# A change to a kernel

A Trainium2 kernel in Tile for eight cores. Each change is traced through the code before it is run; then its result is given, and at the end why.

## The inputs

From the reference program:

~~~python
D_MODEL = 1024
BATCH = 1
SEQ = 1024
DEPTH = 2
N_META = 16
BLOCK = 128
WINDOW = 128
A_HEADS = 8
A_KV_HEADS = 2
A_HEAD_DIM = 64
A_WIDTH = A_HEADS * A_HEAD_DIM
B_HEADS = 8
B_NOPE_DIM = 64
B_ROPE_DIM = 32
B_V_DIM = 64
B_WIDTH = B_HEADS * B_V_DIM
Q_LORA_RANK = 256
KV_LORA_RANK = 128
MIX_WIDTH = A_WIDTH + B_WIDTH
IN_SIZES = (A_WIDTH, A_KV_HEADS * A_HEAD_DIM, A_KV_HEADS * A_HEAD_DIM, A_WIDTH,
            Q_LORA_RANK, KV_LORA_RANK, B_ROPE_DIM, B_WIDTH)
IN_WIDTH = 2 * A_WIDTH + 2 * A_KV_HEADS * A_HEAD_DIM + Q_LORA_RANK + KV_LORA_RANK + B_ROPE_DIM + B_WIDTH
N_BUCKETS = 32
MAX_DISTANCE = 128
ROPE_THETA = 10000.0
EPS = 1e-6
kernel_name = "hymba_swa_mla_hybrid_encoder"
_drawn_inputs = setup_float32
def setup_float32(seed: int = 0) -> dict:
    key = jax.random.key(0)
    ks = jax.random.split(key, 16)
    f32 = jnp.float32
    nrm = lambda k, s, sc: jax.random.normal(k, s, f32) * sc
    gain = lambda k, s: 1.0 + 0.1 * jax.random.normal(k, s, f32)
    return {
        "x": nrm(ks[0], (BATCH, SEQ, D_MODEL), 1.0),
        "meta_tokens": nrm(ks[1], (N_META, D_MODEL), 1.0),
        "rel_bias_table": nrm(ks[2], (N_BUCKETS, A_HEADS), 0.5),
        "norm_in": gain(ks[3], (DEPTH, D_MODEL)),
        "w_in": nrm(ks[4], (DEPTH, D_MODEL, IN_WIDTH), D_MODEL ** -0.5),
        "sink_a": nrm(ks[5], (DEPTH, A_HEADS), 0.5),
        "norm_q_lat": gain(ks[6], (DEPTH, Q_LORA_RANK)),
        "w_uq": nrm(ks[7], (DEPTH, Q_LORA_RANK, B_HEADS * (B_NOPE_DIM + B_ROPE_DIM)), Q_LORA_RANK ** -0.5),
        "norm_kv_lat": gain(ks[8], (DEPTH, KV_LORA_RANK)),
        "w_ukv": nrm(ks[9], (DEPTH, KV_LORA_RANK, B_HEADS * (B_NOPE_DIM + B_V_DIM)), KV_LORA_RANK ** -0.5),
        "norm_out_a": gain(ks[10], (DEPTH, A_WIDTH)),
        "norm_out_b": gain(ks[11], (DEPTH, B_WIDTH)),
        "w_out": nrm(ks[12], (DEPTH, MIX_WIDTH, D_MODEL), MIX_WIDTH ** -0.5),
        "norm_final": gain(ks[13], (D_MODEL,)),
    }
def setup_float32(seed=0):
    import zlib
    import numpy as np
    out = dict(_drawn_inputs(seed))
    spreads = {}
    factors = {'sink_a': 8.0}
    for name, (base, spread) in spreads.items():
        noise = np.random.default_rng([zlib.crc32(name.encode()), seed]).standard_normal(out[name].shape)
        drawn = base * np.exp(spread * noise) if base else spread * noise
        out[name] = __import__('jax').numpy.asarray(drawn.astype(out[name].dtype))
    for name, factor in factors.items():
        out[name] = (out[name] * factor).astype(out[name].dtype)
    return out
def setup_inputs():
    return {k: jnp.asarray(v).astype(jnp.bfloat16) for k, v in setup_float32(0).items()}
~~~

## The kernel

This version passes the check below. Parts that the changes do not touch are left out, as marked.

~~~python
import numpy as np
import ml_dtypes
import concourse.bass as bass
from concourse import mybir
BF = mybir.dt.bfloat16
F32 = mybir.dt.float32
AF = mybir.ActivationFunctionType
OP = mybir.AluOpType
AX = mybir.AxisListType
ALL = [list(range(8))]
EPS = 1e-6
CORES = ("core_a", "core_b", "hbm")
# ... lines 13 to 47 left out
def _rope(scale):
# ... lines 49 to 56 left out
    return (np.concatenate([c, c, -s, s], 0) * scale).astype(np.float32)
def kernel(tc, ins, outs):
    nc = tc.nc
    out = outs[0]
    from contextlib import ExitStack
    with ExitStack() as ctx:
        cst = ctx.enter_context(tc.sbuf_pool(name="cst", bufs=1))
        wk = ctx.enter_context(tc.sbuf_pool(name="wk", bufs=2))
        w1 = ctx.enter_context(tc.sbuf_pool(name="w1", bufs=1))
        wop = ctx.enter_context(tc.sbuf_pool(name="wop", bufs=2))
        wcp = ctx.enter_context(tc.sbuf_pool(name="wcp", bufs=4))
        sm = ctx.enter_context(tc.sbuf_pool(name="sm", bufs=4))
        psp = ctx.enter_context(tc.psum_pool(name="psp", bufs=2))
        drp = ctx.enter_context(tc.tile_pool(name="drp", bufs=1, space=bass.MemoryType.DRAM))
        ctx.enter_context(tc.manual_schedule())
        def PS(tag):
            return psp.tile([128, 512], F32, name=tag, tag=tag)
        nc.scalar.preload_act_table_set("natural_log_exp_and_others")
        def open_layer():
# ... lines 76 to 83 stand in the diff
        KV = cst.tile([128, 10, 260], BF, name="KV")
        KA0 = cst.tile([128, 8, 130], BF, name="KA0")
        bufs0 = open_layer()
        pid_g = nc.gpsimd.partition_id()
        ident_d = nc.inline_tensor(_perms(), name="ident_c")
# ... lines 89 to 91 left out
        cid = cst.tile([128, 264], BF, name="cid")
        nc.sync.dma_start(out=cid[:], in_=ident_d[:, :])
        ident, flip, swap2 = cid[:, 0:128], cid[:, 128:256], cid[:, 256:264]
        gr = cst.tile([16, 128], BF, name="gr")
# ... lines 96 to 98 left out
        m_sb = w1.tile([2, 1024], BF, name="m_sb", tag="gate")
        nc.sync.dma_start(out=m_sb[:], in_=ins["meta_tokens"][:, :])
        wA, wB, wC, wD, wE, wO = {}, {}, {}, {}, {}, {}
        dmas = {}
        eng = nc.sync
        def load_a(l):
            w = ins["w_in"][l].rearrange("(k p) c -> p k c", p=128)
            wA[l] = cst.tile([128, 8, 448], BF, name=f"wA{l}")
            dmas["A", l] = [eng.dma_start(out=wA[l][:, 0:4, 0:416], in_=w[:, 0:4, 1280:1696]),
# ... lines 108 to 121 left out
        def after(insts, other):
            for i in insts:
                tc.add_manual_dep(i.ins, other.ins.name,
                                  mybir.DependencyInfo(mybir.DependencyClass.Sync, mybir.DependencyReason.DATA),
                                  reason="keep the DMA queues clear for an exchange")
# ... lines 127 to 131 left out
        wuq, wukv = {}, {}
# ... lines 133 to 142 left out
        for nm, r0, r1 in (("norm_q_lat", 0, 4), ("norm_kv_lat", 4, 6), ("norm_out_a", 6, 14), ("norm_out_b", 14, 22)):
# ... lines 144 to 151 left out
        for par in range(2):
# ... lines 153 to 156 left out
        ones = cst.tile([128, 128], BF, name="ones")
# ... lines 158 to 176 left out
        for gi, g0 in enumerate((0, 3, 6)):
            n = min(3, 8 - g0)
            ps = PS("nat" if gi < 2 else "ps")
            for k in range(g0, g0 + n):
                o = (k - g0) * 130
                nc.tensor.matmul(ps[:, o:o + 128], lhsT=x_sb[:, k * 128:(k + 1) * 128], rhs=ident, start=True, stop=True)
            for k in range(g0, g0 + n):
                o = (k - g0) * 130
                nc.tensor.matmul(ps[:, o + 128:o + 130], lhsT=m_sb[0:2, k * 128:(k + 1) * 128], rhs=ident[0:2, 0:2],
                                 start=True, stop=True)
            p3 = ps[:, 0:n * 130].rearrange("p (a t) -> p a t", t=130)
            nc.scalar.copy(h0[:, g0:g0 + n, :], p3)
            nc.vector.tensor_tensor(u0[:, g0:g0 + n, :], h0[:, g0:g0 + n, :], gin[:, 0, g0:g0 + n].unsqueeze(2).broadcast_to([128, n, 130]), op=OP.mult)
        for g0 in (0, 4):
            nc.scalar.activation(sq0[:, g0:g0 + 4, :], h0[:, g0:g0 + 4, :], AF.Square)
        nc.gpsimd.memset(KV[:, 0, :], 0.0)
        nc.gpsimd.memset(KV[:, 9, :], 0.0)
        KMt = cst.tile([128, 128], BF, name="KMt")
        nc.gpsimd.memset(KMt[:], 0.0)
        nc.gpsimd.memset(KMt[96:97, 0:16], 1.0)
        QM = cst.tile([128, 2, 2, 4], BF, name="QM")
        nc.gpsimd.memset(QM[:], 0.0)
        VA = cst.tile([128, 9, 128], BF, name="VA")
        kpad = [[cst.tile([128, 402], BF, name=f"kpad{kv}{par}") for par in range(2)] for kv in range(2)]
        swap_a(0)
        nc.gpsimd.memset(VA[:, 0:8, 64:128], 1.0)
        nc.gpsimd.memset(VA[:, 8, :], 0.0)
        nc.gpsimd.memset(VA[0:16, 8, 64:128], 1.0)
        for kv in range(2):
            for par in range(2):
# ... lines 207 to 213 stand in the diff
            nc.scalar.copy(gall[:], g2[:, 0:22])
            gq_ = gall[:, 0:4].rearrange("p (l k) -> p l k", l=2)
            for l in range(2):
                wuq[l] = cst.tile([128, 2, 128], BF, name=f"wuq{l}")
                wukv[l] = cst.tile([128, 128], BF, name=f"wukv{l}")
            for l in range(2):
                nc.scalar.activation(wukv[l][:], wukv_raw[:, l], AF.Copy, scale=gall[:, 4 + l:5 + l])
                for k in range(2):
                    g = gq_[:, l, k:k + 1]
                    nc.scalar.activation(wuq[l][:, k, 0:96], wuq_raw[:, l, k, :], AF.Copy, scale=g)
            for l in range(2):
                nc.vector.tensor_copy(wuq[l][:, :, 96:112], wuq[l][:, :, 80:96])
                nc.vector.tensor_copy(wuq[l][:, :, 112:128], wuq[l][:, :, 64:80])
            for part in range(2):
                nc.vector.tensor_copy(gam[:, :, part * 4:part * 4 + 4],
                                      gall[:, 6 + part * 8:14 + part * 8].rearrange("p (l k) -> p l k", l=2))
        bias = cst.tile([128, 8, 402], BF, name="bias")
        biasm = cst.tile([8, 2, 146], BF, name="biasm")
        def bias_vec():
            vec_d = drp.tile([8, NVEC], BF, name="vec_d")
            vec = w1.tile([8, NVEC], BF, name="vec", tag="P")
            for i, c0 in enumerate(range(0, NVEC, 512)):
                c1 = min(NVEC, c0 + 512)
                ps = PS("pv")
                nc.tensor.matmul(ps[0:8, 0:c1 - c0], lhsT=tab[:], rhs=oneh[:, c0:c1], start=True, stop=True)
                nc.scalar.copy(vec[:, c0:c1], ps[0:8, 0:c1 - c0])
            return vec_d, vec
        def bias_tables(vec_d, vec):
            d = [nc.sync.dma_start(out=vec_d[:], in_=vec[:])]
            vt = vec_d[:, :].tensor
            def toep(off, np_, width):
                return bass.AP(vt, off, [[1, np_], [NVEC, 8], [1, width]])
            off_prev = (pid_s == 0) * (SEG3 - SEG2) + SEG2
            off_next = (pid_s == 7) * (SEG3 - SEG2 - 256) + (SEG2 + 256)
            off_meta = (SEG2 - 143) - ((pid_s >= 1) + (pid_s >= 2)) * 128
            nc.sync.dma_start(out=bias[:, :, 16:144], in_=toep(off_prev, 128, 128))
            nc.sync.dma_start(out=bias[:, :, 144:272], in_=toep(SEG2 + 128, 128, 128))
            nc.sync.dma_start(out=bias[:, :, 272:400], in_=toep(off_next, 128, 128))
            nc.sync.dma_start(out=bias[:, :, 0:16], in_=toep(off_meta, 128, 16))
            for par in range(2):
                for i2 in range(2):
                    off = (SEG2 + 254 + (i2 * 2 + par) * NVEC) - pid_s * 2
                    nc.sync.dma_start(out=biasm[par * 4 + i2 * 2:par * 4 + i2 * 2 + 2, :, 0:144],
                                      in_=bass.AP(vt, off, [[1, 2], [4 * NVEC, 2], [1, 144]]))
            return d
        def rsq(out_ap, in_ap, scale, tmp, eps=EPS):
            nc.scalar.activation(tmp, in_ap, AF.Ln, bias=eps, scale=scale)
# ... lines 261 to 268 stand in the diff
                    nc.tensor.matmul(psC[:, j * 130:(j + 1) * 130], lhsT=wA[l][:, k, j * 128:(j + 1) * 128], rhs=u[:, k, :],
                                     start=(k == 0), stop=(k == 7))
            csq = wk.tile([128, 3, 130], BF, name="csq", tag="csq")
            nc.scalar.activation(csq[:], psC[:, 0:390].rearrange("p (a t) -> p a t", t=130), AF.Square)
            psM = PS("pa")
            for k in range(8):
                nc.tensor.matmul(psM[:, 0:130], lhsT=ones[:], rhs=sq[:, k, :], start=(k == 0), stop=(k == 7))
            r = wk.tile([128, 130], F32, name="r", tag="r")
            tmp = wk.tile([128, 130], F32, name="tmp", tag="tmp")
            rsq(r[:], psM[:, 0:130], 1.0 / 1024, tmp[:])
            ee = wk.tile([128, 130], F32, name="ee", tag="ee")
            nc.vector.tensor_scalar(ee[:], psM[:, 0:130], EPS / 1024, EPS * EPS, op0=OP.mult, op1=OP.add)
            psR = PS("pa")
            for k in range(8):
                nc.tensor.matmul(psR[:, 0:130], lhsT=wA[l][:, k, 320:448], rhs=u[:, k, :], start=(k == 0), stop=(k == 7))
            psN = PS("nat")
            nc.tensor.matmul(psN[:, 0:130], lhsT=ones[:], rhs=csq[:, 0, :], start=True, stop=False)
            nc.tensor.matmul(psN[:, 0:130], lhsT=ones[:], rhs=csq[:, 1, :], start=False, stop=True)
            nc.tensor.matmul(psN[:, 130:260], lhsT=twos[:], rhs=csq[:, 2, :], start=True, stop=True)
            csr = wk.tile([128, 130], F32, name="csr", tag="csr")
            v = w1.tile([128, 2, 130], F32, name="v", tag="v")
            f = w1.tile([128, 2, 130], F32, name="f", tag="f")
            krt = wk.tile([128, 130], F32, name="krt", tag="krt")
            kr = wk.tile([128, 130], BF, name="kr", tag="kr")
            r8 = wk.tile([128, 130], F32, name="r8", tag="r8")
            nc.vector.scalar_tensor_tensor(v[:], psN[:, 0:260].rearrange("p (a t) -> p a t", t=130), 1.0 / 256,
                                           ee[:].unsqueeze(1).broadcast_to([128, 2, 130]), op0=OP.mult, op1=OP.add)
            rsq(f[:], v[:], 1.0, v[:], eps=0.0)
            nc.vector.tensor_tensor(csr[64:128], ropek[64:128], r[64:128], op=OP.mult)
            nc.vector.tensor_tensor(krt[64:128], psR[64:128, 0:130], csr[64:128], op=OP.mult)
            nc.vector.tensor_tensor(kr[64:96], krt[64:96], krt[96:128], op=OP.add)
            mine = w1.tile([128, 3, 130], BF, name="mine", tag="mine")
            nc.vector.tensor_tensor(mine[:, 0:2], psC[:, 0:260].rearrange("p (a t) -> p a t", t=130),
                                    f[:, 0:1, :].broadcast_to([128, 2, 130]), op=OP.mult)
            sent = nc.vector.tensor_tensor(mine[:, 2], psC[:, 260:390], f[:, 1], op=OP.mult)
# ... lines 304 to 309 stand in the diff
                    nc.tensor.matmul(psK[:, j * 130:(j + 1) * 130], lhsT=wB[l][:, k, j * 128:(j + 1) * 128], rhs=u[:, k, :],
                                     start=(k == 0), stop=(k == 7))
            mine2 = w1.tile([128, 2, 130], BF, name="mine2", tag="mine2")
            nc.vector.tensor_tensor(mine2[:], psK[:, 0:260].rearrange("p (a t) -> p a t", t=130),
                                    r[:].unsqueeze(1).broadcast_to([128, 2, 130]), op=OP.mult)
            inc2 = cc.remote_dma_broadcast_einops(KV[:, 1:9], mine2[:].rearrange("p a t -> p (a t)"), remote_sem=s2,
                                                  repeat="R p f -> S p R f")
            nc.vector.tensor_scalar_mul(r8[:], r[:], 0.125)
            cc.wait_inc(s1, inc1, acquire=[G1[:], KA[64:96]])
            QA = w1.tile([128, 4, 130], BF, name="QA", tag="QA")
            for g0 in (0, 2):
                ps = PS("ps")
                for j in range(2):
                    for k in range(8):
                        nc.tensor.matmul(ps[:, j * T:(j + 1) * T], lhsT=wC[l][:, k, (g0 + j) * 128:(g0 + j + 1) * 128],
                                         rhs=u[:, k, 0:T], start=(k == 0), stop=(k == 7))
# ... lines 326 to 344 stand in the diff
                        for k in range(8):
                            nc.tensor.matmul(ps[:, j * T:(j + 1) * T], lhsT=wt[:, k, c:c + 128], rhs=u[:, k, 0:T],
# ... lines 347 to 367 stand in the diff
            grp = ((0, 3), (3, 6), (6, 8))
            def prep_k(i):
                s0, s1_ = grp[i]
                n = s1_ - s0
                ps = PS("nat")
                nc.tensor.matmul(ps[:, 0:n * 130], lhsT=wukv[l][:], rhs=G1[:, s0:s1_, 260:390], start=True, stop=True)
                nc.scalar.copy(KA[0:64, s0:s1_, :], ps[0:64, 0:n * 130].rearrange("p (a t) -> p a t", t=130))
            def prep_q(i):
                s0, s1_ = grp[i]
                n = s1_ - s0
                ps = PS("ps")
                for k in range(2):
                    nc.tensor.matmul(ps[:, 0:n * 130], lhsT=wuq[l][:, k, :], rhs=G1[:, s0:s1_, k * 130:(k + 1) * 130],
                                     start=(k == 0), stop=(k == 1))
                p3 = ps[:, 0:n * 130].rearrange("p (a t) -> p a t", t=130)
                nc.scalar.activation(QB[0:64, s0:s1_, :], p3[0:64], AF.Copy, scale=96.0 ** -0.5)
# ... lines 384 to 403 stand in the diff
            cc.wait_inc(s2, inc2, acquire=[KV[:, 1:9]])
            for kv in range(2):
                src = slice(kv * 64, kv * 64 + 64)
                for par in range(2):
                    dst = slice(par * 64, par * 64 + 64)
                    kp = kpad[kv][par]
                    nc.gpsimd.tensor_copy(kp[dst, 16:400].rearrange("p (a t) -> p a t", t=128), KV[src, bass.ds(pid_g, 3), 0:128])
                    nc.gpsimd.tensor_copy(kp[dst, 0:16].rearrange("p (a t) -> p a t", t=2), KV[src, 1:9, 128:130])
            nc.gpsimd.tensor_copy(bias[:, :, 400:401], snk_b[:, l, :].unsqueeze(2))
            vband = w1.tile([128, 400], BF, name="vband", tag="vband")
            nc.gpsimd.tensor_copy(vband[:, 16:400].rearrange("p (a t) -> p a t", t=128), KV[:, bass.ds(pid_g, 3), 130:258])
            nc.gpsimd.tensor_copy(vband[:, 0:16].rearrange("p (a t) -> p a t", t=2), KV[:, 1:9, 258:260])
            if not last:
                km = [w1.tile([128, 146], BF, name=f"km{kv}", tag=f"km{kv}") for kv in range(2)]
                vm = w1.tile([128, 144], BF, name="vm", tag="vm")
                for kv in range(2):
                    for par in range(2):
                        pr = slice(par * 64, par * 64 + 64)
                        nc.gpsimd.tensor_copy(QM[pr, kv, par, :].rearrange("p (a t) -> p a t", t=2), QA[pr, kv * 2:kv * 2 + 2, 128:130])
                        src = slice(kv * 64, kv * 64 + 64)
                        nc.gpsimd.tensor_copy(km[kv][pr, 16:144], KV[src, 1, 0:128])
                        nc.gpsimd.tensor_copy(km[kv][pr, 0:16].rearrange("p (a t) -> p a t", t=2), KV[src, 1:9, 128:130])
                nc.gpsimd.tensor_copy(vm[:, 16:144], KV[:, 1, 130:258])
                nc.gpsimd.tensor_copy(vm[:, 0:16].rearrange("p (a t) -> p a t", t=2), KV[:, 1:9, 258:260])
                nc.gpsimd.memset(km[0][:, 144:146], 0.0)
# ... lines 429 to 456 stand in the diff
                    PTs[c] = wk.tile([128, 9, 256], BF, name="PT", tag="PT")
                ps = PS("ps")
                js = range(2 * p, min(9, 2 * p + 2))
                for i, j in enumerate(js):
                    kk = KA[0:97, j, 0:128] if j < 8 else KMt[0:97, :]
                    nc.tensor.matmul(ps[:, i * 256:(i + 1) * 256], lhsT=kk, rhs=QB[0:97, 2 * c:2 * c + 2, 0:128], start=True, stop=True)
                n = len(js)
                nc.scalar.activation(PTs[c][:, js[0]:js[0] + n, :], ps[:, 0:n * 256].rearrange("p (a t) -> p a t", t=256), AF.Exp)
# ... lines 465 to 479 stand in the diff
                    n = 512 if i < 2 else 16
                    kk = KA[0:96, 4 * i:4 * i + 4, 0:128] if i < 2 else KMt[0:96, 0:16]
                    nc.tensor.matmul(ps[0:16, 0:n], lhsT=qm[0:96], rhs=kk, start=True, stop=True)
                    nc.vector.reduce_max(mxa[0:16, 8, i:i + 1], ps[0:16, 0:n], axis=AX.X)
                    yield
                nm = sm.tile([128, 2], BF, name="nm", tag="nm")
                nc.vector.tensor_reduce(nm[0:16, 0:1], mxa[0:16, 8, :], axis=AX.X, op=OP.max, negate=True)
                ps = PS("pa")
                nc.tensor.matmul(ps[:, 0:16], lhsT=nm[0:16, 0:1].broadcast_to([16, 128]), rhs=ident[0:16, 0:16], start=True, stop=True)
                lag.append(lambda ps=ps: nc.scalar.copy(qm[96:97], ps[96:97, 0:16]))
                yield
                yield
                PTq = w1.tile([128, 9, 16], BF, name="PTq", tag="PTq")
                ps = PS("pa")
                for j in range(9):
                    kk = KA[0:97, j, 0:128] if j < 8 else KMt[0:97, :]
                    nc.tensor.matmul(ps[:, j * 16:(j + 1) * 16], lhsT=kk, rhs=qm[0:97], start=True, stop=True)
                lag.append(lambda ps=ps: nc.scalar.activation(PTq[:], ps[:, 0:144].rearrange("p (a t) -> p a t", t=16), AF.Exp))
                yield
                yield
                po = PS("pa")
                for j in range(9):
                    nc.tensor.matmul(po[:, 0:16], lhsT=VA[:, j, :], rhs=PTq[:, j, :], start=(j == 0), stop=(j == 8))
                def fin_():
# ... lines 504 to 510 stand in the diff
            YA = w1.tile([128, 4, 130], BF, name="YA", tag="YA")
            P = w1.tile([128, 8, 402], BF, name="P", tag="P")
            nmx = w1.tile([128, 8], F32, name="nmx", tag="nmx")
            den = w1.tile([128, 8], F32, name="den", tag="den")
            rden = w1.tile([128, 8], F32, name="rden", tag="rden")
            V2 = w1.tile([100, 4, 2, 2, 64], BF, name="V2", tag="V2")
            PTAs, dgs = {}, {}
            def a_vals():
                ps = PS("pa")
                for i in range(4):
                    nc.tensor.matmul(ps[0:100, i * 128:(i + 1) * 128], lhsT=vband[:, i * 100:(i + 1) * 100], rhs=ident, start=True, stop=True)
                def c_():
                    nc.scalar.copy(V2[:, :, :, 0, :], ps[0:100, :].rearrange("p (a b c) -> p a b c", a=4, b=2))
                    nc.gpsimd.tensor_copy(V2[:, :, :, 1, :], V2[:, :, :, 0, :])
                lag.append(c_)
            def a_logits(h):
                kv = h // 4
                ps = PS("pa")
                nc.tensor.matmul(ps[:, 0:401], lhsT=QA[:, h // 2, 0:128], rhs=kpad[kv][h % 2][:, 0:401], start=True, stop=False)
                nc.tensor.matmul(ps[:, 0:401], lhsT=flip, rhs=bias[:, h, 0:401], start=False, stop=True)
                nc.vector.tensor_reduce(nmx[:, h:h + 1], ps[:, 0:401], axis=AX.X, op=OP.max, negate=True)
                lag.append(lambda: nc.scalar.activation(P[:, h, 0:401], ps[:, 0:401], AF.Exp, bias=nmx[:, h:h + 1],
                                                        accum_out=den[:, h:h + 1]))
            def a_den(kv):
                hs = slice(kv * 4, kv * 4 + 4)
                nc.vector.reciprocal(rden[:, hs], den[:, hs])
                dgs[kv] = wk.tile([128, 4, 128], BF, name="dg", tag="dg")
                nc.gpsimd.tensor_tensor(dgs[kv][:], ident.unsqueeze(1).broadcast_to([128, 4, 128]),
# ... lines 539 to 548 left out
            def a_pv(kv):
                po = PS("pa")
# ... lines 551 to 559 left out
            def a_meta():
# ... lines 561 to 578 left out
                def c2(ps=ps):
                    for kv in range(2):
                        nc.scalar.activation(Pm[:, kv, 0:145], ps[0:8, kv * 146:kv * 146 + 145], AF.Exp, bias=nmm[:, kv:kv + 1],
                                             accum_out=dm[:, kv:kv + 1])
# ... lines 583 to 599 left out
                po = PS("pa")
# ... lines 601 to 604 left out
                def c3():
                    for kv in range(2):
                        for par in range(2):
                            pr = slice(par * 64, par * 64 + 64)
                            nc.vector.tensor_copy(YA[pr, kv * 2:kv * 2 + 2, 128:130],
                                                  po[pr, kv * 8 + par * 4:kv * 8 + par * 4 + 4].rearrange("p (a t) -> p a t", t=2))
                lag.append(c3)
                yield
            def window():
                for op, h in ((a_vals, None), (a_logits, 0), (a_logits, 1), (a_logits, 2), (a_logits, 3), (a_logits, 4), (a_logits, 5),
                              (a_den, 0), (a_logits, 6), (a_trans, 0), (a_logits, 7), (a_trans, 1), (a_trans, 2), (a_den, 1), (a_trans, 3),
                              (a_trans, 4), (a_pv, 0), (a_trans, 5), (a_trans, 6), (a_trans, 7), (None, None), (a_pv, 1)):
                    if op is None:
                        yield
                    elif h is None:
                        op()
                        yield
                    else:
                        op(h)
                        if op is not a_den:
                            yield
            def both(a, b, wait=0):
                live = [a, b]
                n = 0
                while live:
                    for g in list(live):
                        if g is b and n < wait:
                            continue
                        if next(g, "end") == "end":
# ... lines 634 to 666 stand in the diff
                        S(c, p)
                    if c > 0:
                        V(c - 1, p)
                    if c + 2 < 4 and p < 4:
# ... lines 671 to 683 stand in the diff
                load_x(1, wC, "C", 0, 512, "wC")
                load_x(1, wD, "D", 768, 1280, "wD")
                load_x(1, wE, "E", 1696, 2208, "wE")
                after(dmas["C", 1], fin)
            else:
                load_o(1)
                after(dmas["O", 1], sent)
# ... lines 691 to 716 stand in the diff
        u1 = wk.tile([128, 8, 130], BF, name="u", tag="u")
        sq1 = w1.tile([128, 8, 130], BF, name="sq", tag="sq")
        swap_a(1)
        pso = [PS(t) for t in ("nat", "nat", "ps", "ps", "pv", "pv", "pa")]
        for mt in range(7):
            for e in range(4):
                nc.tensor.matmul(pso[mt][:, 0:130], lhsT=wO[0][:, e, mt * 128:(mt + 1) * 128], rhs=YG[:, e, :], start=(e == 0), stop=False)
        norm_b()
        pso.append(PS("pa"))
        for mt in range(8):
            for e in (range(4, 8) if mt < 7 else range(8)):
                nc.tensor.matmul(pso[mt][:, 0:130], lhsT=wO[0][:, e, mt * 128:(mt + 1) * 128], rhs=YG[:, e, :],
                                 start=(mt == 7 and e == 0), stop=(e == 7))
            nc.vector.tensor_tensor(h1[:, mt, :], pso[mt][:, 0:130], h0[:, mt, :], op=OP.add)
            nc.scalar.activation(u1[:, mt, :], h1[:, mt, :], AF.Copy, scale=gin[:, 1, mt:mt + 1])
            nc.scalar.activation(sq1[:, mt, :], h1[:, mt, :], AF.Square)
        bufs1 = open_layer()
        late = {}
        def more_pool():
            late["hb"] = w1.tile([128, 8, 128], BF, name="hb", tag="G1")
            nc.gpsimd.tensor_copy(late["hb"][:], h1[:, :, 0:128])
        YG, norm_b = layer(1, u1, sq1, True, bufs1, more_pool)
        hb = late["hb"]
        gfin = w1.tile([128, 1024], BF, name="gfin", tag="ez")
        gf = ins["norm_final"][:]
        nc.sync.dma_start(out=gfin[:], in_=bass.AP(gf.tensor, gf.offset, [[0, 128], [1, 1024]]))
        pf = [PS("nat"), PS("nat")]
        sq2 = cst.tile([128, 2], F32, name="sq2")
        junk = w1.tile([128, 512], BF, name="junk", tag="VM")
        for hf in range(2):
# ... lines 747 to 753 left out
        for hf in range(2):
# ... lines 755 to 761 left out
        of = w1.tile([128, 1024], BF, name="of", tag="QB")
        for hf in range(2):
# ... lines 764 to 766 left out
        with tc.collective(replica_groups=ALL, shared_outs=[FO[:]], sems=1) as cc:
            (s4,) = cc.sems
            inc = cc.remote_dma_broadcast_einops(FO[:], of[:], remote_sem=s4, repeat="R p f -> S p R f")
            cc.wait_inc(s4, inc, acquire=[FO[:]])
# ... lines 771 to 773 left out
~~~

## The check

Each version is built for the chip and then run in the instruction-level simulator with its race detector on. The run must end, and the outputs must be finite and agree with the reference within bounds. A version can fail by a data race, a semaphore race, a deadlock, NaN or inf, wrong values, a read of memory that it has not written, or a refusal by the build. The simulator fills memory that was never written with NaN and refuses most reads of bytes that still belong to an earlier tile. Tile gives a tile its slot at its first write; tiles of one tag take their slots in the order in which the code first writes them, while other ready work may be reordered; a deadlock over slots is found when the kernel is built.

## Change 1, to the kernel above

~~~diff
--- before.py
+++ after.py
@@ -76,8 +76,9 @@
             b = {}
             b["G1"] = w1.tile([128, 8, 390], BF, name="G1", tag="G1")
             b["KA"] = KA0
-            b["YB"] = w1.tile([128, 8, 130], BF, name="YB", tag="YB")
-            cm = tc.collective(replica_groups=ALL, shared_outs=[b["G1"][:], b["KA"][64:96], KV[:, 1:9], b["YB"][0:64]], sems=3)
+            b["YR"] = w1.tile([128, 8, 64], BF, name="YR", tag="YR")
+            b["YBm"] = w1.tile([64, 8, 2], BF, name="YBm", tag="YBm")
+            cm = tc.collective(replica_groups=ALL, shared_outs=[b["G1"][:], b["KA"][64:96], KV[:, 1:9], b["YR"][:], b["YBm"][:]], sems=4)
             b["cm"] = cm
             b["cc"] = cm.__enter__()
             return b
@@ -207,7 +208,7 @@
                 nc.gpsimd.memset(kpad[kv][par][(1 - par) * 64:(1 - par) * 64 + 64, :], 0.0)
                 nc.gpsimd.memset(kpad[kv][par][par * 64:par * 64 + 64, 400:402], 0.0)
         gall = cst.tile([128, 22], F32, name="gall")
-        gam = cst.tile([128, 2, 8], F32, name="gam")
+        gam = cst.tile([128, 2, 8], BF, name="gam")
         def small_weights():
             g2 = PS("pv")
             nc.tensor.matmul(g2[:, 0:22], lhsT=gr2[:], rhs=ident[0:22, 0:22], start=True, stop=True)
@@ -261,8 +262,8 @@
             nc.scalar.activation(out_ap, tmp, AF.Exp, scale=-0.5)
         def layer(l, u, sq, last, b, more_pool):
             T = 128 if last else 130
-            cc, G1, KA, YB = b["cc"], b["G1"], b["KA"], b["YB"]
-            s1, s2, s3 = cc.sems
+            cc, G1, KA, YR, YBm = b["cc"], b["G1"], b["KA"], b["YR"], b["YBm"]
+            s1, s2, s3, s4 = cc.sems
             psC = PS("nat")
             for j in range(3):
                 for k in range(8):
@@ -304,6 +305,9 @@
             inc1 = cc.remote_dma_broadcast_einops(G1[:], mine[:].rearrange("p a t -> p (a t)"), remote_sem=s1,
                                                   repeat="R p f -> S p R f")
             inc1 += cc.remote_dma_broadcast_einops(KA[64:96], kr[64:96, :], remote_sem=s1, repeat="R p f -> S p R f")
+            if l == 0:
+                small_weights()
+                vd = bias_vec()
             psK = PS("ps")
             for j in range(2):
                 for k in range(8):
@@ -326,19 +330,17 @@
                 nc.vector.tensor_tensor(QA[:, g0:g0 + 2, 0:T], ps[:, 0:2 * T].rearrange("p (a t) -> p a t", t=T),
                                         r8[:, 0:T].unsqueeze(1).broadcast_to([128, 2, T]), op=OP.mult)
             if l == 0:
-                small_weights()
-                vd = bias_vec()
+                after(bias_tables(*vd), sent)
                 load_x(0, wD, "D", 768, 1280, "wD")
                 load_x(0, wE, "E", 1696, 2208, "wE")
-                after(dmas["D", 0], sent)
-                bias_tables(*vd)
                 load_o(0)
             z = w1.tile([128, 8, T], BF, name="z", tag="z")
             ez = w1.tile([128, 8, T], F32, name="ez", tag="ez")
             gate = w1.tile([128, 8, T], BF, name="gate", tag="gate")
-            def gates():
-                for g0, n in ((0, 3), (3, 1), (4, 3), (7, 1)):
-                    wt = wD[l] if g0 < 4 else wE[l]
+            def gates(part):
+                w0 = part * 4
+                wt = wE[l] if part else wD[l]
+                for g0, n in ((w0, 3), (w0 + 3, 1)):
                     ps = PS("pa")
                     for j in range(n):
                         c = (g0 + j) % 4 * 128
@@ -347,21 +349,22 @@
                                              start=(k == 0), stop=(k == 7))
                         if j < n - 1:
                             yield
-                    nc.vector.tensor_tensor(z[:, g0:g0 + n, :], ps[:, 0:n * T].rearrange("p (a t) -> p a t", t=T),
-                                            r[:, 0:T].unsqueeze(1).broadcast_to([128, n, T]), op=OP.mult)
+                    lag.append(lambda ps=ps, g0=g0, n=n: nc.vector.tensor_tensor(
+                        z[:, g0:g0 + n, :], ps[:, 0:n * T].rearrange("p (a t) -> p a t", t=T),
+                        r[:, 0:T].unsqueeze(1).broadcast_to([128, n, T]), op=OP.mult))
                     yield
-                    if g0 in (3, 7):
-                        c = slice(g0 - 3, g0 + 1)
-                        nc.vector.tensor_scalar_max(ez[:, c], z[:, c], -80.0)
-                        nc.scalar.activation(ez[:, c], ez[:, c], AF.Exp, scale=-1.0)
-                        nc.scalar.activation(ez[:, c], ez[:, c], AF.Ln, bias=1.0)
-                        nc.scalar.activation(ez[:, c], ez[:, c], AF.Exp, scale=-1.0)
-            def gate_mults():
-                nc.gpsimd.tensor_tensor(gate[:], z[:], ez[:], op=OP.mult)
-                nc.gpsimd.tensor_tensor(gate[:], gate[:], gam[:, l, :].unsqueeze(2).broadcast_to([128, 8, T]), op=OP.mult)
-            if last:
-                for _ in gates():
-                    pass
+                c = slice(w0, w0 + 4)
+                lag.append(lambda: nc.vector.tensor_scalar_max(ez[:, c], z[:, c], -80.0))
+                yield
+                nc.scalar.activation(ez[:, c], ez[:, c], AF.Exp, scale=-1.0)
+                yield
+                nc.scalar.activation(ez[:, c], ez[:, c], AF.Ln, bias=1.0)
+                yield
+                nc.scalar.activation(gate[:, c], ez[:, c], AF.Exp, scale=-1.0)
+                e = nc.vector if part else nc.gpsimd
+                e.tensor_tensor(gate[:, c], gate[:, c], z[:, c], op=OP.mult)
+                e.tensor_tensor(gate[:, c], gate[:, c], gam[:, l, c].unsqueeze(2).broadcast_to([128, 4, T]), op=OP.mult)
+                yield
             gm = w1.tile([128, 16], BF, name="gm", tag="gm")
             nc.gpsimd.tensor_copy(gm[:].rearrange("p (a t) -> p a t", t=2), G1[:, :, 388:390])
             QB = w1.tile([128, 8, 130], BF, name="QB", tag="QB")
@@ -384,20 +387,56 @@
                 tq = wk.tile([128, 3, 130], F32, name="tq", tag="tq")
                 nc.vector.tensor_tensor(tq[64:128, 0:n], p3[64:128], ropeq[64:128, s0:s1_, :], op=OP.mult)
                 nc.vector.tensor_tensor(QB[64:96, s0:s1_, :], tq[64:96, 0:n], tq[96:128, 0:n], op=OP.add)
+            def prep_v():
+                ps = PS("pa")
+                for s in range(8):
+                    nc.tensor.matmul(ps[:, s * 64:(s + 1) * 64], lhsT=G1[:, s, 260:388], rhs=wukv[l][:, 64:128], start=True, stop=True)
+                nc.scalar.copy(VA[:, 0:8, 0:64], ps[:, 0:512].rearrange("p (a t) -> p a t", t=64))
+                ps = PS("pa")
+                nc.tensor.matmul(ps[0:16, 0:64], lhsT=gm[:], rhs=wukv[l][:, 64:128], start=True, stop=True)
+                nc.scalar.copy(VA[0:16, 8, 0:64], ps[0:16, 0:64])
+            mxa = w1.tile([128, 9, 3], F32, name="mxa", tag="mxa")
+            nms = {}
+            lag = []
+            def N(c, i):
+                t, hf = 2 * c + i // 2, i % 2
+                ps = PS("nat")
+                nc.tensor.matmul(ps[:, :], lhsT=QB[0:96, t, 0:128], rhs=KA[0:96, 4 * hf:4 * hf + 4, 0:128], start=True, stop=True)
+                nc.vector.reduce_max(mxa[:, t, hf:hf + 1], ps[:, :], axis=AX.X)
+                if i == 3 and c > 0:
+                    row_max(c)
+            def N_meta(t0, t1):
+                ps = PS("pa")
+                for t in range(t0, t1):
+                    nc.tensor.matmul(ps[:, t * 16:(t + 1) * 16], lhsT=QB[0:96, t, 0:128], rhs=KMt[0:96, 0:16], start=True, stop=True)
+                nc.vector.reduce_max(mxa[:, t0:t1, 2], ps[:, t0 * 16:t1 * 16].rearrange("p (a t) -> p a t", t=16), axis=AX.X)
+            def row_max(c):
+                nms[c] = sm.tile([128, 2], BF, name="nm", tag="nm")
+                nc.vector.tensor_reduce(nms[c][:], mxa[:, 2 * c:2 * c + 2, :], axis=AX.X, op=OP.max, negate=True)
+            def R(c):
+                ps = PS("ps")
+                for i in range(2):
+                    nc.tensor.matmul(ps[:, i * 128:(i + 1) * 128], lhsT=nms[c][:, i:i + 1].broadcast_to([128, 128]), rhs=ident,
+                                     start=True, stop=True)
+                nc.scalar.copy(QB[96:97, 2 * c:2 * c + 2, 0:128], ps[96:97, 0:256].rearrange("p (a t) -> p a t", t=128))
             prep_k(0)
             prep_q(0)
             prep_k(1)
             prep_k(2)
+            nc.gpsimd.tensor_copy(KMt[0:96, 0:16].rearrange("p (a t) -> p a t", t=2), KA[0:96, :, 128:130])
+            N(0, 0)
+            N(0, 1)
             prep_q(1)
+            N(0, 2)
+            N(0, 3)
             prep_q(2)
-            ps = PS("pa")
-            for s in range(8):
-                nc.tensor.matmul(ps[:, s * 64:(s + 1) * 64], lhsT=G1[:, s, 260:388], rhs=wukv[l][:, 64:128], start=True, stop=True)
-            nc.scalar.copy(VA[:, 0:8, 0:64], ps[:, 0:512].rearrange("p (a t) -> p a t", t=64))
-            ps = PS("pa")
-            nc.tensor.matmul(ps[0:16, 0:64], lhsT=gm[:], rhs=wukv[l][:, 64:128], start=True, stop=True)
-            nc.scalar.copy(VA[0:16, 8, 0:64], ps[0:16, 0:64])
-            nc.gpsimd.tensor_copy(KMt[0:96, 0:16].rearrange("p (a t) -> p a t", t=2), KA[0:96, :, 128:130])
+            N_meta(0, 2)
+            row_max(0)
+            prep_v()
+            R(0)
+            N(1, 0)
+            N(1, 1)
+            N_meta(2, 8)
             qm = w1.tile([128, 16], BF, name="qm", tag="qm")
             if not last:
                 nc.gpsimd.tensor_copy(qm[0:96].rearrange("p (a t) -> p a t", t=2), QB[0:96, :, 128:130])
@@ -429,28 +468,9 @@
                 nc.gpsimd.memset(km[1][:, 144:146], 0.0)
                 nc.gpsimd.tensor_copy(biasm[:, :, 144:145], snkm_b[:, l, :].unsqueeze(2))
             else:
-                gate_mults()
                 more_pool()
-            mxa = w1.tile([128, 9, 3], F32, name="mxa", tag="mxa")
-            YT = w1.tile([64, 8, 130], BF, name="YT", tag="YT")
-            nms = {}
-            lag = []
-            def N(c, i):
-                t, hf = 2 * c + i // 2, i % 2
-                ps = PS("nat")
-                nc.tensor.matmul(ps[:, :], lhsT=QB[0:96, t, 0:128], rhs=KA[0:96, 4 * hf:4 * hf + 4, 0:128], start=True, stop=True)
-                nc.vector.reduce_max(mxa[:, t, hf:hf + 1], ps[:, :], axis=AX.X)
-                if i == 3 and c > 0:
-                    row_max(c)
-            def row_max(c):
-                nms[c] = sm.tile([128, 2], BF, name="nm", tag="nm")
-                nc.vector.tensor_reduce(nms[c][:], mxa[:, 2 * c:2 * c + 2, :], axis=AX.X, op=OP.max, negate=True)
-            def R(c):
-                ps = PS("ps")
-                for i in range(2):
-                    nc.tensor.matmul(ps[:, i * 128:(i + 1) * 128], lhsT=nms[c][:, i:i + 1].broadcast_to([128, 128]), rhs=ident,
-                                     start=True, stop=True)
-                nc.scalar.copy(QB[96:97, 2 * c:2 * c + 2, 0:128], ps[96:97, 0:256].rearrange("p (a t) -> p a t", t=128))
+            YN = w1.tile([128, 8, 64], BF, name="YN", tag="YN")
+            YTm = w1.tile([64, 8, 2], BF, name="YTm", tag="YTm")
             PTs, pvs = {}, {}
             def S(c, p):
                 if p == 0:
@@ -465,15 +485,16 @@
             def V(c, p):
                 if p == 0:
                     pvs[c] = PS("pv")
-                for j in range(2 * p, min(9, 2 * p + 2)):
-                    nc.tensor.matmul(pvs[c][:, 0:256], lhsT=VA[:, j, :], rhs=PTs[c][:, j, :], start=(j == 0), stop=(j == 8))
+                for n in range((0, 4, 8, 12, 15)[p], (4, 8, 12, 15, 18)[p]):
+                    i, j = n // 9, n % 9
+                    nc.tensor.matmul(pvs[c][:, i * 65:i * 65 + 65], lhsT=PTs[c][:, j, i * 128:(i + 1) * 128], rhs=VA[:, j, 0:65],
+                                     start=(j == 0), stop=(j == 8))
             def F(c):
-                po = pvs[c]
-                rc = wk.tile([64, 256], F32, name="rc", tag="rc")
-                nc.scalar.activation(rc[:], po[64:128, 0:256], AF.Ln)
-                nc.scalar.activation(rc[:], rc[:], AF.Exp, scale=-1.0)
-                return nc.vector.tensor_tensor(YT[:, 2 * c:2 * c + 2, 0:128], po[0:64, 0:256].rearrange("p (a t) -> p a t", t=128),
-                                               rc[:].rearrange("p (a t) -> p a t", t=128), op=OP.mult)
+                p3 = pvs[c][:, 0:130].rearrange("p (a t) -> p a t", t=65)
+                rc = wk.tile([128, 2], F32, name="rc", tag="rc")
+                nc.vector.reciprocal(rc[:], p3[:, :, 64])
+                return nc.vector.tensor_tensor(YN[:, 2 * c:2 * c + 2, :], p3[:, :, 0:64], rc[:].unsqueeze(2).broadcast_to([128, 2, 64]),
+                                               op=OP.mult)
             def b_meta():
                 for i in range(3):
                     ps = PS("pa")
@@ -504,7 +525,7 @@
                     rq = sm.tile([64, 16], F32, name="rq", tag="rq")
                     nc.scalar.activation(rq[:], po[64:128, 0:16], AF.Ln)
                     nc.scalar.activation(rq[:], rq[:], AF.Exp, scale=-1.0)
-                    nc.vector.tensor_tensor(YT[:, :, 128:130], po[0:64, 0:16].rearrange("p (a t) -> p a t", t=2),
+                    nc.vector.tensor_tensor(YTm[:], po[0:64, 0:16].rearrange("p (a t) -> p a t", t=2),
                                             rq[:].rearrange("p (a t) -> p a t", t=2), op=OP.mult)
                 lag.append(fin_)
                 yield
@@ -634,33 +655,22 @@
                             live.remove(g)
                     n += 1
                     yield
-            def chain():
-                if last:
-                    yield from window()
-                else:
-                    yield from both(gates(), b_meta())
-                    gate_mults()
-                    yield from both(window(), a_meta(), 4)
-            fill = chain()
+            def then(*gs):
+                for g in gs:
+                    yield from g
+            fill = then(window() if last else both(window(), then(b_meta(), a_meta())), gates(0), gates(1))
             def flush():
                 todo = lag[:]
                 lag.clear()
                 for fn in todo:
                     fn()
-            def step():
-                flush()
-                return next(fill, "end")
-            ps = PS("pa")
-            for i in range(4):
-                N(0, i)
-            for t in range(8):
-                nc.tensor.matmul(ps[:, t * 16:(t + 1) * 16], lhsT=QB[0:96, t, 0:128], rhs=KMt[0:96, 0:16], start=True, stop=True)
-            nc.vector.reduce_max(mxa[:, 0:8, 2], ps[:, 0:128].rearrange("p (a t) -> p a t", t=16), axis=AX.X)
-            row_max(0)
-            R(0)
-            for i in range(4):
-                N(1, i)
-            fin = None
+            def step(n=1):
+                for _ in range(n):
+                    flush()
+                    end = next(fill, "end")
+                return end
+            N(1, 2)
+            N(1, 3)
             for c in range(5):
                 for p in range(5):
                     if c < 4:
@@ -671,13 +681,17 @@
                         N(c + 2, p)
                     if p == 2 and c + 1 < 4:
                         R(c + 1)
-                    if c < 4 and (c > 0 or p > 1 or not last):
+                    if 0 < c < 4:
+                        step(2 if p % 2 else 1)
+                    elif c == 0 and p > 1:
                         step()
                 if 0 < c < 4:
                     lag.append(lambda c=c: F(c - 1))
             flush()
             fin = F(3)
-            inc3 = cc.remote_dma_broadcast_einops(YB[0:64, :, 0:T], YT[:, :, 0:T], remote_sem=s3, rearrange="R p S t -> S p R t")
+            if not last:
+                inc4 = cc.remote_dma_broadcast_einops(YBm[:], YTm[:], remote_sem=s4, rearrange="R p S t -> S p R t")
+            inc3 = cc.remote_dma_broadcast_einops(YR[:], YN[:], remote_sem=s3, rearrange="R p S f -> S p R f")
             if l == 0:
                 load_a(1)
                 load_x(1, wB, "B", 512, 768, "wB")
@@ -691,26 +705,39 @@
             while step() != "end":
                 pass
             flush()
-            cc.wait_inc(s3, inc3, acquire=[YB[0:64]])
+            if not last:
+                cc.wait_inc(s4, inc4, acquire=[YBm[:]])
+            cc.wait_inc(s3, inc3, acquire=[YR[:]])
             b["cm"].__exit__(None, None, None)
             YG = w1.tile([128, 8, T], BF, name="YG", tag="YG")
             ysq = w1.tile([128, 8, T], BF, name="ysq", tag="ysq")
             ry = w1.tile([128, 2, T], F32, name="ry", tag="ry")
             tmy = w1.tile([128, 2, T], F32, name="tmy", tag="tmy")
-            YB4 = YB[:].rearrange("p (a e) t -> p a e t", e=2)
-            def out_norm(part, Y):
-                c = slice(part * 4, part * 4 + 4)
-                nc.scalar.activation(ysq[:, c, :], Y, AF.Square)
-                nc.vector.tensor_tensor(YG[:, c, :], Y, gate[:, c, :], op=OP.mult)
+            def out_norm(Y, sq_, g, out_, ry_, tmy_, n):
+                nc.vector.tensor_tensor(sq_, Y, Y, op=OP.mult)
+                nc.vector.tensor_tensor(out_, Y, g, op=OP.mult)
                 ps = PS("pa")
                 for i in range(4):
-                    nc.tensor.matmul(ps[:, 0:T], lhsT=ones[:], rhs=ysq[:, part * 4 + i, :], start=(i == 0), stop=(i == 3))
-                rsq(ry[:, part, :], ps[:, 0:T], 1.0 / 512, tmy[:, part, :])
-                nc.vector.tensor_tensor(YG[:, c, :], YG[:, c, :], ry[:, part:part + 1, :].broadcast_to([128, 4, T]), op=OP.mult)
-            out_norm(0, YA[:, :, 0:T])
+                    nc.tensor.matmul(ps[:, 0:n], lhsT=ones[:], rhs=sq_[:, i, :], start=(i == 0), stop=(i == 3))
+                rsq(ry_, ps[:, 0:n], 1.0 / 512, tmy_)
+                nc.vector.tensor_tensor(out_, out_, ry_.unsqueeze(1).broadcast_to([128, 4, n]), op=OP.mult)
+            out_norm(YA[:, :, 0:T], ysq[:, 0:4, :], gate[:, 0:4, :], YG[:, 0:4, :], ry[:, 0, :], tmy[:, 0, :], T)
             def norm_b():
-                nc.vector.tensor_copy(YB4[64:128, :, 0, 0:T], YB4[0:64, :, 1, 0:T])
-                out_norm(1, YB4[:, :, 0, 0:T])
+                ssq = sm.tile([128, 1], F32, name="ssq", tag="ssq")
+                nc.scalar.activation(ysq[:, 4:8, 0:128], YR[:].rearrange("p (a e) f -> p a (e f)", e=2), AF.Square, accum_out=ssq[:])
+                rsq(ssq[:], ssq[:], 1.0 / 512, ssq[:])
+                dgb = wk.tile([128, 128], BF, name="dgb", tag="dgb")
+                nc.vector.tensor_scalar_mul(dgb[:], ident, ssq[:])
+                ps = PS("pa")
+                for i in range(4):
+                    nc.tensor.matmul(ps[:, i * 128:(i + 1) * 128], lhsT=YR[:, 2 * i:2 * i + 2, :].rearrange("p a f -> p (a f)"), rhs=dgb[:],
+                                     start=True, stop=True)
+                nc.vector.tensor_tensor(YG[:, 4:8, 0:128], ps[:, :].rearrange("p (a t) -> p a t", t=128), gate[:, 4:8, 0:128], op=OP.mult)
+            if not last:
+                YBx = w1.tile([128, 4, 2], BF, name="YBx", tag="YBx")
+                for par in range(2):
+                    nc.gpsimd.tensor_copy(YBx[par * 64:par * 64 + 64], YBm[:].rearrange("p (a e) t -> p a e t", e=2)[:, :, par, :])
+                out_norm(YBx[:], ysq[:, 4:8, 128:130], gate[:, 4:8, 128:130], YG[:, 4:8, 128:130], ry[:, 1, 128:130], tmy[:, 1, 128:130], 2)
             return YG, norm_b
         YG, norm_b = layer(0, u0, sq0, False, bufs0, None)
         h1 = cst.tile([128, 8, 130], F32, name="h1")
~~~

### Trace

1. Hunks in order.
- open_layer: `YB` gives way to `YR` [128,8,64] and `YBm` [64,8,2]; `sems` 3 to 4.
- `gam`: F32 to BF.
- layer head: unpacks four semaphores.
- `small_weights()` and `bias_vec()` move ahead of psK (tag "pv"; w1 tag "P" for `vec`).
- `after(bias_tables(*vd), sent)` replaces the dependency on `dmas["D", 0]`.
- `gates(part)`: one half per generator, z drain put in `lag`, sigmoid written to `gate`, products on gpsimd or vector.
- prep: `prep_v`, `N`, `N_meta`, `row_max`, `R` defined earlier and interleaved; KMt copy earlier.
- `V`, `F`: output token-major, two 65-column groups per "pv" bank; `YN`, `YTm` replace `YT`.
- Fill order: window with b_meta then a_meta, then gates(0), gates(1); `step(n)`.
- Exchange: `inc4` on s4 for meta (layer 0 only), `inc3` for YR.
- out_norm and norm_b rewritten with `dgb`, `ssq`, `YBx`.

2. Space. YB and YT took 2080 bytes each per partition; YR plus YBm take 1056, and YN plus YTm the same. `rc` falls from 2x1024 to 2x8 bytes, while `dgb` adds 2x256 and YBx 16. The total falls, before any padding of small tiles.

3. Early small_weights. It writes wukv, wuq and gam, and prep_k is the first reader, later in code. `vec` takes tag "P" before `P` is first written. `bias_tables` then reads vec by DMA on sync. The three pieces of `bias_vec` use "pv" and each is drained by `nc.scalar.copy` at once. `sent` precedes the DMA that now depends on it, so no cycle arises. The definitions of tab and oneh are in lines left out, but both predate `layer`.

4. Prep order. N(0,0) reads QB tile 0 (prep_q(0) covers 0..2) and KA[0:96,0:4]; N(0,1) reads KA 4..7, all filled by prep_k(0..2). N(0,2) and N(0,3) read tile 1. N_meta(0,2) reads KMt[0:96,0:16], now copied before it and after prep_k. row_max(0) reads mxa[:,0:2,0:3]: columns 0 and 1 from N, column 2 from N_meta(0,2). N(1,0) and N(1,1) read tile 2; N(1,2) and N(1,3) read tile 3, after prep_q(1). N(1,3) calls row_max(1), whose column 2 came from N_meta(2,8). N(2,3) at c=0, p=3 gives nms[2], and R(2) runs at c=1, p=2. All names are defined before their calls.

5. V with real numbers. p=0 covers n=0..3 (i=0, j=0..3), p=2 covers n=8..11 (i=0 j=8, then i=1 j=0..2), p=4 covers n=15..17 (i=1, j=6..8). Does the second `start=True` damage the first group? The Trainium skill, under PSUM, says a first matmul clears bits over the bank and not data. Group 0 ended at n=8, before n=9, so its sums stand.
Column 64 of VA is 1.0 for j<8 and 1.0 in rows 0..15 for j=8, so output column 64 is the denominator. PT rows 16..127 at j=8 are finite, as KMt is memset, and multiply zero VA rows.

6. Slots for "pv" and PT. pvs[0] is opened at c=1, pvs[1] at c=2, pvs[2] at c=3. F(0) goes in lag at the end of c=1 and is flushed in c=2, before pvs[2] needs its slot. pvs[3] at c=4 needs F(1), flushed in c=3. F(2) is flushed after the loop, then F(3). PT of c reuses that of c-2, last read at iteration c-1, p=4. F has one PSUM input with SBUF `rc`; YN is in SBUF.

7. Is YTm filled before inc4? Steps in the loop: three at c=0, then 1+2+1+2+1=7 for each of c=1,2,3, in all 24. b_meta yields eight times, so `fin_` is flushed by about step 9. inc4 follows in code and reads YTm as an ordinary operand. In layer 1 YTm has no write and takes no slot; inc4 and its wait are both under `if not last`.

8. "pa" with two slots. Each fill step may open one tile from window and one from meta; the next `flush()` issues the drains. b_meta's three reduce_max drains are immediate. Parts of a_trans, a_pv and a_meta are left out, so their exact pairing cannot be formed; printed pieces drain on the next step. gates holds one tile over three steps, but runs after `both` ends. No printed pairing leaves a drain waiting on a later "pa" write.

9. gates closures. The z lambda binds ps, g0 and n. The max lambda reads `c`, which is a slice by then and private to each generator. The z drain flushes one step before the max, and the max flushes before Exp is issued. Then ez = exp(-z), ln(1+ez), gate = exp(-that) = sigmoid, times z, times gam: the earlier product with one added bf16 rounding. `lag` exists before the generators run.

10. Weight reuse. Layer 0 now runs much of gates after `load_x(1, wD, ...)` and `load_x(1, wE, ...)`. Could wD[0] be overwritten early, or a cycle form? gates index `wD[l]` with l=0, an older tile. A tile is released only after all its accessors, these late ones included, so the load waits on PE. For a cycle, PE would need something behind that DMA on sync. The remaining gates read wD[0], wE[0], u and r, whose loads or writes are earlier; inc3 was issued earlier too. The exit of the collective comes after the gates. The sync queue waits and is then released. The pool choice in load_x is left out, but neither a shared tag nor one slot each closes a cycle here.

11. Exchange layout. YN is [token, tile S, 64]; core S receives YR[token, head R, 64], all 128 partitions, T not involved. YBm receives [64, R, 2]. Each uses its own semaphore, and waits on s4 and s3 carry the matching increments. In layer 1 s4 has neither increment nor wait, and YBm is shared but unread. Could layer 1 reopen YR while layer 0 reads it? `norm_b()` is called before `bufs1 = open_layer()`, and the YBm copies are earlier still.

12. norm_b. ssq sums 512 squares per token in F32; rsq gives the reciprocal root; dgb = ident times that scalar. matmul with lhsT = YR heads 2i, 2i+1 as [128 tokens, 128] and rhs = dgb gives [feature, token] scaled per token. Feature order is head 2i in partitions 0..63 and 2i+1 in 64..127, the order of the old YB4 copy. The four matmuls write disjoint 128-column ranges of one bank, none accumulates. YG[:,4:8,0:128] is then written; columns 128:130 come from YBx through out_norm, with ry_ [128,2] broadcast to [128,4,2]. One "pa" tile is used beside pso[6], and is drained before pso[7] needs it.

13. New operands. gpsimd touches only SBUF (gate, z, gam, YBx). Vector products with two SBUF inputs start at partition 0. PSUM offsets 65x4 = 260 bytes are element-aligned. Rounding of dgb to bf16 costs at most about 0.4 percent per token.

14. Weighing. No fault was followed to a failure. The riskiest new access is the late read of wD[0]/wE[0] behind the layer-1 loads; `wt = wE[l] if part else wD[l]` together with release after all accessors closes it. Remaining doubt lies in the left-out "pa" uses and in the unused s4 and YBm of layer 1. The forecast is that the version passes.

Verdict before the run: it passes the check (chance of passing: 77 in 100).

### Result

The version passed the check.

## Why change 1 passed

A near version deadlocked:

~~~text
concourse.bass_interp.DeadlockException: Deadlock detected!
Tile pa_686 (needed by I-687, InstMatmult from kernel.py::517) is waiting for a slot of tag 'pa' (without tag= or offset=, a tile's tag is its name) of pool 'psp' (bufs=2); all of that tag's slots are held by pa_677, pa_681.
If the tiles on a line above must be live at the same time, raise bufs= for their tag or give some of them another tag.
Core 0, ins I-688, InstMatmult from kernel.py::517 deadlocked waiting for instruction I-687, InstMatmult from kernel.py::517 to start in instruction I-688
[cut]
~~~

From that version to this one:

~~~diff
--- before.py
+++ after.py
@@ -666,6 +666,6 @@
                     fn()
             def step(n=1):
-                flush()
                 for _ in range(n):
+                    flush()
                     end = next(fill, "end")
                 return end
~~~

The likeliest place to break was the two-slot tag `pa`. In `a_logits` the Exp that last reads the tile is only put in `lag`, so its slot is freed only once `flush()` has emitted that drain.

The three steps at `c == 0` are fill steps 1 to 3 and `c=1, p=0` is step 4. `step(2)` at `c=1, p=1` is steps 5 and 6. In layer 0, step 5 runs `a_logits(3)` while `b_meta` is at an empty yield. Step 6 runs `a_logits(4)` and then the `b_meta` matmuls with `rhs=qm[0:97]`, which open a third `pa` tile.

With `flush()` inside the loop, the Exp for head 3 is emitted between the two steps, so that slot can be freed in time. The near version flushed once before both: the third tile waited for a slot whose drain came later in code.

The message agrees. Counted from the hunk headers, kernel.py::517 is that `b_meta` matmul. `pa_686` waits while `pa_677` and `pa_681` hold both slots; these are likely the tiles of heads 3 and 4, which the message does not say. The rule that the tile waits for a slot of its tag comes from the message; the emission order, which each engine keeps under `tc.manual_schedule()`, comes from the code. That deadlock was found while building, so nothing of it reached a chip.

The trace in hindsight. Step 8 decided it: "the next `flush()` issues the drains" is the protection. It did not run `step(2)` by hand or quote the `flush()` inside its loop, and step 14 named the wD/wE reuse as riskiest instead of `pa`.

One clause of step 4 is false: the KA rows that N reads are not "all filled by prep_k(0..2)". `prep_k` copies only `KA[0:64]`; rows 64 to 95 come from the peers' `kr` broadcast, for which reads after `cc.wait_inc(s1, inc1, acquire=[G1[:], KA[64:96]])` wait, so the order it concludes still holds. Recounted: 24 loop steps, 8 `b_meta` yields, `fin_` flushed at step 9.

Step 3's "three pieces" rests on `NVEC`, which is not printed; step 10 rests on the left-out `load_x`. The pass settles, in the simulator, the doubts on the left-out `pa` uses and on layer 1's unused s4 and YBm.

To carry over. When a change lets one call advance a filler generator several times, run that call by hand and count the tiles opened per tag between flushes against `bufs`, with deferred drains counted as still holding their slots.
